# A change to a kernel

A Trainium2 kernel in Tile. Each change is traced through the code before it is run; then its result is given, and at the end why.

## The inputs

From the reference program:

~~~python
D_MODEL = 1024
BATCH = 1
SEQ = 512
DEPTH = 2
N_MIXERS = 2
N_A_LAYERS = (DEPTH + 1) // 2
N_B_LAYERS = DEPTH // 2
SSM_GROUP = 16
SSM_GROUPS = D_MODEL // SSM_GROUP
SSM_STATE = 64
N_DIR = 2
DT_MIN = 1e-3
DT_MAX = 1e-1
CONV_WIDTH = 3
MEM_LEN = 256
XATTN_HEADS = 4
XATTN_HEAD_DIM = D_MODEL // XATTN_HEADS
D_FF = 4 * D_MODEL
EPS = 1e-6
kernel_name = "hybrid_s5_shortconv_encoder"
~~~

The reference program's inputs, by name, type and shape:

~~~text
x: float32 [1, 512, 1024]
mem: float32 [1, 256, 1024]
norm_mix: float32 [2, 1024]
norm_xattn: float32 [2, 1024]
norm_mem: float32 [2, 1024]
norm_ffn: float32 [2, 1024]
norm_final: float32 [1024]
a_w_in: float32 [1, 1024, 1024]
a_lambda_re: float32 [1, 2, 64, 64]
a_lambda_im: float32 [1, 2, 64, 64]
a_log_dt: float32 [1, 2, 64]
a_b_re: float32 [1, 2, 64, 64, 16]
a_b_im: float32 [1, 2, 64, 64, 16]
a_c_re: float32 [1, 2, 64, 16, 64]
a_c_im: float32 [1, 2, 64, 16, 64]
a_d: float32 [1, 64, 16]
a_w_glu: float32 [1, 1024, 1024]
a_w_out: float32 [1, 1024, 1024]
b_w_in: float32 [1, 1024, 3072]
b_conv_w: float32 [1, 3, 1024]
b_w_out: float32 [1, 1024, 1024]
x_w_q: float32 [2, 1024, 1024]
x_w_kv: float32 [2, 1024, 2048]
x_w_o: float32 [2, 1024, 1024]
f_w1: float32 [2, 1024, 4096]
f_w2: float32 [2, 4096, 1024]
~~~

## The kernel

This version passes the check below.

~~~python
import math
from contextlib import ExitStack
import numpy as np
import concourse.bacc
import concourse.bass as bass
import concourse.tile as tile
from concourse import mybir
from concourse._compat import with_exitstack
from concourse.bass_utils import run_bass_kernel_spmd
F32 = mybir.dt.float32
F32R = mybir.dt.float32r
I32 = mybir.dt.int32
AF = mybir.ActivationFunctionType
ALU = mybir.AluOpType
AX = mybir.AxisListType
P = 128
S = 512
D = 1024
KT = D // P
ML = 256
NH = 4
FF = 4096
G = 64
T = 8
NC = S // T
EPS = 1e-6
MAGIC = 1.5 * 2.0**23
OFF_G = 0
OFF_CONV = 72
OFF_D = 96
OFF_PAT = 112
OFF_LRE = 128
OFF_LIM = 192
OFF_LDT = 256
OFF_ID = 320
NSM = 448
NPG = 30
@with_exitstack
def tile_encoder(ctx, tc, xT, xN, memT, memN, small, b_re, b_im, c_re, c_im, a_w_in, a_w_glu,
                 a_w_out, b_w_in, b_w_out, x_w_q, x_w_kv, x_w_o, f_w1, f_w2, out):
    nc = tc.nc
    v = nc.vector
    act = nc.scalar
    pe = nc.tensor
    cpool = ctx.enter_context(tc.tile_pool(name="cpool", bufs=1))
    rpool = ctx.enter_context(tc.tile_pool(name="rpool", bufs=2))
    bpool = ctx.enter_context(tc.tile_pool(name="bpool", bufs=1))
    stpool = ctx.enter_context(tc.tile_pool(name="stpool", bufs=2))
    pgpool = ctx.enter_context(tc.tile_pool(name="pgpool", bufs=NPG))
    pspool = ctx.enter_context(tc.tile_pool(name="pspool", bufs=6, space=bass.MemoryType.PSUM))
    psfill = ctx.enter_context(tc.tile_pool(name="psfill", bufs=2, space=bass.MemoryType.PSUM))
    dpool = ctx.enter_context(tc.tile_pool(name="dpool", bufs=1, space=bass.MemoryType.DRAM))
    s5 = ExitStack()
    s5pool = s5.enter_context(tc.tile_pool(name="s5pool", bufs=1, reuse_waits="tile"))
    uid = [0]
    def nm(s):
        uid[0] += 1
        return f"{s}_{uid[0]}"
    def page(shape, dt=F32, name="pg"):
        return pgpool.tile([P] + list(shape), dt, tag="pg", name=nm(name))
    def bank(shape, name="ps"):
        return pspool.tile([P] + list(shape), F32, tag="ps", name=nm(name))
    def fbank(shape, name="pf"):
        return psfill.tile([P] + list(shape), F32, tag="pf", name=nm(name))
    sm = cpool.tile([P, NSM], F32, name="sm")
    nc.sync.dma_start(out=sm, in_=small)
    ident = sm[:, OFF_ID:OFF_ID + P]
    ones = cpool.tile([P, P], F32, name="ones")
    nc.gpsimd.memset(ones, 1.0)
    epsb = cpool.tile([P, 1], F32, name="epsb")
    nc.gpsimd.memset(epsb, EPS)
    warm = cpool.tile([P, 1], F32, name="warm")
    act.activation(warm, epsb, AF.Sqrt)
    def gain(vec, k):
        o = OFF_G + vec * KT + k
        return sm[:, o:o + 1]
    G_MIX, G_XATT, G_MEM, G_FFN, G_FIN = 0, 2, 4, 6, 8
    def wblock(w, c0, k0=0):
        return w[k0 * P:(k0 + KT) * P, c0:c0 + 256].rearrange("(k p) m -> p k m", p=P)
    def stage_load(src, eng=None):
        st = stpool.tile([P, KT, 256], F32, tag="st", name=nm("st"))
        (eng or nc.sync).dma_start(out=st, in_=src)
        return st
    stream = []
    for w in (a_w_glu, a_w_out, x_w_q[0], x_w_o[0]):
        stream += [wblock(w, 256 * i) for i in range(4)]
    def mlp_blocks(l):
        r = []
        for q in range(4):
            r += [wblock(f_w1[l], q * 1024 + 256 * i) for i in range(4)]
            r += [wblock(f_w2[l], 256 * i, 8 * q) for i in range(4)]
        return r
    stream += mlp_blocks(0)
    for i in range(4):
        for part in (0, 2, 1):
            stream.append(wblock(b_w_in, part * 1024 + 256 * i))
    stream += [wblock(x_w_kv[1], 256 * i) for i in range(8)]
    for w in (b_w_out, x_w_q[1], x_w_o[1]):
        stream += [wblock(w, 256 * i) for i in range(4)]
    stream += mlp_blocks(1)
    loaded = []
    split = []
    pos = {"dma": 0, "split": 0, "use": 0}
    def pump_dma(ahead):
        while pos["dma"] < len(stream) and pos["dma"] - pos["split"] < ahead:
            loaded.append(stage_load(stream[pos["dma"]]))
            pos["dma"] += 1
    def pump_split(ahead):
        while pos["split"] < pos["dma"] and pos["split"] - pos["use"] < ahead:
            st = loaded[pos["split"]]
            tiles = []
            for half in range(2):
                src = st[:, 4 * half:4 * half + 4, :]
                hi = page([4, 256], F32R, "wh")
                lo = page([4, 256], F32R, "wl")
                act.copy(hi, src)
                v.tensor_tensor(out=lo, in0=src, in1=hi, op=ALU.subtract)
                tiles.append((hi, lo))
            split.append(tiles)
            pos["split"] += 1
    def pump(ahead=2):
        pump_dma(2)
        pump_split(ahead)
        pump_dma(2)
    def next_block():
        if pos["use"] >= pos["split"]:
            pump_dma(2)
            pump_split(1)
        t = split[pos["use"]]
        pos["use"] += 1
        return t
    def wsl(t, k, m, lo):
        return t[k // 4][lo][:, k % 4, m * P:(m + 1) * P]
    def mm3(ps, wh, wl, xh, xl, start, stop):
        pe.matmul(ps, lhsT=wh, rhs=xh, start=start, stop=False)
        pe.matmul(ps, lhsT=wh, rhs=xl, start=False, stop=False)
        pe.matmul(ps, lhsT=wl, rhs=xh, start=False, stop=stop)
    def lin_block(xs, hooks=None):
        t = next_block()
        ps = [bank([S], "lin") for _ in range(2)]
        for k in range(KT):
            if hooks and k in hooks:
                for f in hooks[k]:
                    f()
            xh, xl = xs(k)
            for m in range(2):
                mm3(ps[m], wsl(t, k, m, 0), wsl(t, k, m, 1), xh, xl, k == 0, k == KT - 1)
        return ps
    class Act2:
        def __init__(self, name):
            self.name = name
            self.h = {}
            self.l = {}
        def need(self, k):
            if k // 2 not in self.h:
                self.h[k // 2] = page([2, S], F32R, self.name + "h")
                self.l[k // 2] = page([2, S], F32R, self.name + "l")
        def hi(self, k):
            self.need(k)
            return self.h[k // 2][:, k % 2, :]
        def lo(self, k):
            self.need(k)
            return self.l[k // 2][:, k % 2, :]
        def __call__(self, k):
            return self.hi(k), self.lo(k)
    def split_to(a, k, src, from_act=True):
        if from_act:
            act.copy(a.hi(k), src)
        else:
            v.tensor_copy(a.hi(k), src)
        v.tensor_tensor(out=a.lo(k), in0=src, in1=a.hi(k), op=ALU.subtract)
    class Stats:
        def __init__(self):
            self.acc = None
        def add(self, hk, first):
            sq = tmp("sq")
            act.activation(sq, hk, AF.Square)
            if first:
                self.first = sq
            elif self.acc is None:
                self.acc = rpool.tile([P, S], F32, tag="acc", name=nm("acc"), bufs=1)
                v.tensor_tensor(out=self.acc, in0=sq, in1=self.first, op=ALU.add)
            else:
                v.tensor_tensor(out=self.acc, in0=self.acc, in1=sq, op=ALU.add)
        def sum(self):
            ps = bank([S], "nsum")
            pe.matmul(ps, lhsT=ones, rhs=self.acc, start=True, stop=True)
            return ps
    def rstd_of(ps):
        r = rpool.tile([P, S], F32, tag="rs", name=nm("rs"))
        act.activation(r, ps, AF.Sqrt, scale=1.0 / D, bias=epsb)
        v.reciprocal(r, r)
        return r
    def r2_of(ps):
        r = rpool.tile([P, S], F32, tag="rs", name=nm("r2"))
        v.tensor_scalar(out=r, in0=ps, scalar1=1.0 / D, scalar2=EPS, op0=ALU.mult, op1=ALU.add)
        v.reciprocal(r, r)
        return r
    man = ExitStack()
    man.enter_context(tc.manual_schedule())
    hn = []
    xbig = bpool.tile([P, 2 * KT, S], F32, tag="big", name="xbig")
    win = [stpool.tile([P, KT, 256], F32, tag="st", name=nm("st"))]
    w0 = wblock(a_w_in, 0)
    for kp in range(4):
        xp = xbig[:, 2 * kp:2 * kp + 2, :]
        nc.sync.dma_start(out=xp, in_=xT[256 * kp:256 * kp + 256, :].rearrange("(k p) n -> p k n", p=P))
        nc.sync.dma_start(out=win[0][:, 2 * kp:2 * kp + 2, :], in_=w0[:, 2 * kp:2 * kp + 2, :])
        hn.append(xp)
    bf = [page([G, 16], F32, "bf") for _ in range(2)]
    nc.sync.dma_start(out=bf[0], in_=b_re)
    nc.sync.dma_start(out=bf[1], in_=b_im)
    win.append(stage_load(wblock(a_w_in, 256)))
    xn = [xbig[:, KT + 2 * i:KT + 2 * i + 2, :].rearrange("p a n -> p (a n)") for i in range(4)]
    for i in range(4):
        nc.sync.dma_start(out=xn[i], in_=xN[P * i:P * i + P, :])
    cf = []
    def c_load():
        for src in (c_re, c_im):
            cf.append(page([G, 16], F32, "cf"))
            nc.sync.dma_start(out=cf[-1], in_=src)
        cf.append(page([G, 16], F32, "cs"))
    for k in range(KT):
        xk = hn[k // 2][:, k % 2, :]
        act.activation(xk, xk, AF.Copy, scale=gain(G_MIX, k))
    def token_rstd(srcs, dst):
        n = len(srcs)
        ss = s5pool.tile([P, n], F32, name=nm("ss"))
        for i in range(n):
            act.activation(srcs[i], srcs[i], AF.Square, accum_out=ss[:, i:i + 1])
        act.activation(ss, ss, AF.Sqrt, scale=1.0 / D, bias=epsb)
        def rest():
            v.reciprocal(ss, ss)
            dg = page([n, P], F32, "dg")
            for i in range(n):
                act.activation(dg[:, i, :], ident, AF.Copy, scale=ss[:, i:i + 1])
            ps = fbank([n, P], "rb")
            pe.matmul(ps, lhsT=ones, rhs=dg, start=True, stop=True)
            act.copy(dst, ps.rearrange("p n q -> p (n q)"))
        return rest
    def sm64(o):
        return sm[:, o:o + G]
    lre, lim, ldt = sm64(OFF_LRE), sm64(OFF_LIM), sm64(OFF_LDT)
    tabp = [page([1024], F32, "tab") for _ in range(5)]
    tn = [0]
    def t64(n=1):
        i = tn[0]
        if (i % 1024) + 64 * n > 1024:
            i = (i // 1024 + 1) * 1024
        tn[0] = i + 64 * n
        return tabp[i // 1024][:, i % 1024:i % 1024 + 64 * n]
    def tt(o, a, b, op):
        v.tensor_tensor(out=o, in0=a, in1=b, op=op)
    def ts(o, a, s1, op0, s2=None, op1=None):
        if s2 is None:
            v.tensor_scalar(out=o, in0=a, scalar1=s1, scalar2=None, op0=op0)
        else:
            v.tensor_scalar(out=o, in0=a, scalar1=s1, scalar2=s2, op0=op0, op1=op1)
    def stt(o, a, s, b, op0, op1):
        v.scalar_tensor_tensor(out=o, in0=a, scalar=s, in1=b, op0=op0, op1=op1)
    def rint(o, a, mul):
        ts(o, a, mul, ALU.mult, MAGIC, ALU.add)
        ts(o, o, -MAGIC, ALU.add)
    def exp_ops(o, x):
        xc, n, r, acc = t64(), t64(), t64(), t64()
        ni = t64().bitcast(I32)
        cs = [1.0 / math.factorial(k) for k in range(9)]
        ops = [lambda: ts(xc, x, 88.5, ALU.min, -87.0, ALU.max),
               lambda: ts(n, xc, 1.0 / math.log(2.0), ALU.mult, MAGIC, ALU.add),
               lambda: ts(n, n, -MAGIC, ALU.add),
               lambda: stt(r, n, -0.693359375, xc, ALU.mult, ALU.add),
               lambda: stt(r, n, 2.12194440e-4, r, ALU.mult, ALU.add),
               lambda: ts(n, n, 127.0, ALU.add, float(2**23), ALU.mult),
               lambda: ts(acc, r, cs[8], ALU.mult),
               lambda: v.tensor_copy(ni, n)]
        for k in range(7, 0, -1):
            ops.append(lambda k=k: stt(acc, acc, cs[k], r, ALU.add, ALU.mult))
        ops.append(lambda: stt(o, acc, 1.0, ni.bitcast(F32), ALU.add, ALU.mult))
        return ops
    def merge(*lists):
        lists = [list(x) for x in lists]
        while any(lists):
            for x in lists:
                if x:
                    x.pop(0)()
    dt, den, t0, zr, zi, er = t64(), t64(), t64(), t64(), t64(), t64()
    merge(exp_ops(dt, ldt),
          [lambda: tt(den, lre, lre, ALU.mult), lambda: tt(t0, lim, lim, ALU.mult),
           lambda: tt(den, den, t0, ALU.add), lambda: v.reciprocal(den, den)])
    tt(zr, lre, dt, ALU.mult)
    tt(zi, lim, dt, ALU.mult)
    kk, rr, hh, z2 = t64(), t64(), t64(), t64()
    sn, cs_ = t64(), t64()
    scoef = [(-1.0) ** i / math.factorial(2 * i + 1) for i in range(8)]
    ccoef = [(-1.0) ** i / math.factorial(2 * i) for i in range(9)]
    trig = [lambda: ts(kk, zi, 1.0 / math.pi, ALU.mult, MAGIC, ALU.add),
            lambda: ts(kk, kk, -MAGIC, ALU.add)]
    for c in (3.140625, 0.0009670257568359375, 6.2771141529083251953e-7, 1.2154201256553420762e-10):
        trig.append(lambda c=c: stt(rr, kk, -c, zi if c > 3 else rr, ALU.mult, ALU.add))
    trig.append(lambda: tt(z2, rr, rr, ALU.mult))
    sign = [lambda: ts(hh, kk, 0.5, ALU.mult, MAGIC, ALU.add), lambda: ts(hh, hh, -MAGIC, ALU.add),
            lambda: stt(hh, hh, -2.0, kk, ALU.mult, ALU.add), lambda: tt(hh, hh, hh, ALU.mult),
            lambda: ts(hh, hh, -2.0, ALU.mult, 1.0, ALU.add)]
    sin_ops = [lambda: ts(sn, z2, scoef[7], ALU.mult)]
    cos_ops = [lambda: ts(cs_, z2, ccoef[8], ALU.mult)]
    for i in range(7, 0, -1):
        if i < 7:
            sin_ops.append(lambda i=i: stt(sn, sn, scoef[i], z2, ALU.add, ALU.mult))
        cos_ops.append(lambda i=i: stt(cs_, cs_, ccoef[i], z2, ALU.add, ALU.mult))
    sin_ops.append(lambda: stt(sn, sn, 1.0, rr, ALU.add, ALU.mult))
    eo = exp_ops(er, zr)
    merge(trig, eo[:9])
    merge(sin_ops, cos_ops, eo[9:], sign)
    tt(er, er, hh, ALU.mult)
    pw = [t64(9).rearrange("p (k g) -> p k g", k=9) for _ in range(2)]
    nc.gpsimd.memset(pw[0][:, 0, :], 1.0)
    nc.gpsimd.memset(pw[1][:, 0, :], 0.0)
    stt(pw[0][:, 1, :], cs_, 1.0, er, ALU.add, ALU.mult)
    tt(pw[1][:, 1, :], sn, er, ALU.mult)
    def bc(a, n):
        return a.unsqueeze(1).to_broadcast([P, n, G])
    def cmul_ops(dst, a, b, n, u):
        br, bi = bc(b[0], n), bc(b[1], n)
        return [lambda: tt(dst[0], a[0], br, ALU.mult), lambda: tt(u[0], a[1], bi, ALU.mult),
                lambda: tt(dst[1], a[0], bi, ALU.mult), lambda: tt(u[1], a[1], br, ALU.mult),
                lambda: tt(dst[0], dst[0], u[0], ALU.subtract), lambda: tt(dst[1], dst[1], u[1], ALU.add)]
    u8 = [t64(8).rearrange("p (k g) -> p k g", k=8) for _ in range(2)]
    def un(a, b):
        return [x[:, a:b, :] for x in u8]
    def pk(a, b):
        return [x[:, a:b, :] for x in pw]
    def p1(k):
        return [x[:, k, :] for x in pw]
    nr, t1, t2, t3 = t64(), t64(), t64(), t64()
    fr, fi = t64(), t64()
    are, aim = p1(1)
    f_ops = [lambda: ts(nr, are, -1.0, ALU.add), lambda: tt(t1, aim, lim, ALU.mult),
             lambda: tt(t2, aim, lre, ALU.mult), lambda: tt(t0, nr, lre, ALU.mult),
             lambda: tt(t3, nr, lim, ALU.mult), lambda: tt(fr, t0, t1, ALU.add),
             lambda: tt(fi, t2, t3, ALU.subtract), lambda: tt(fr, fr, den, ALU.mult),
             lambda: tt(fi, fi, den, ALU.mult)]
    merge(cmul_ops(pk(2, 3), pk(1, 2), p1(1), 1, un(0, 1)), f_ops)
    merge(cmul_ops(pk(3, 5), pk(1, 3), p1(2), 2, un(0, 2)))
    merge(cmul_ops(pk(5, 9), pk(1, 5), p1(4), 4, un(0, 4)))
    fm = [page([8, G], F32, "fm") for _ in range(2)]
    merge(cmul_ops(fm, pk(0, 8), [fr, fi], 8, u8))
    es = page([2, G, 8], F32, "es")
    es2 = page([2, G, 8], F32, "es2")
    eq = page([2, G, 8], F32, "eq")
    eq2 = [rpool.tile([P, G, 8], F32, tag="rs", name=nm("eq2")),
           rpool.tile([P, G, 8], F32, tag="acc", name=nm("eq2"), bufs=1)]
    for i in range(2):
        act.copy(es[0:64, i], fm[i][0:64, ::-1, :].rearrange("p k g -> p g k"))
        v.tensor_copy(es[64:128, i], fm[i][64:128].rearrange("p k g -> p g k"))
    bs = page([G, 16], F32, "bs")
    tt(bs, bf[0], bf[1], ALU.add)
    tt(es2[:, 0], es[:, 1], es[:, 0], ALU.subtract)
    tt(es2[:, 1], es[:, 0], es[:, 1], ALU.add)
    rstd = rpool.tile([P, S], F32, tag="rs", name=nm("rs"))
    x_rest = token_rstd(xn, rstd)
    a1 = cpool.tile([P, 2, G], F32, name="a1")
    a2 = cpool.tile([P, 2, G], F32, name="a2")
    dd = s5pool.tile([P, 16, 16], F32, name="dd")
    def late_tables():
        act.copy(a1[:, 0, :], pw[0][:, 8, :])
        act.copy(a1[:, 1, :], pw[0][:, 8, :])
        act.mul(a2[:, 0, :], pw[1][:, 8, :], -1.0)
        act.copy(a2[:, 1, :], pw[1][:, 8, :])
        for i in range(2):
            act.copy(eq[0:64, i], pw[i][0:64, 1:9, :].rearrange("p k g -> p g k"))
            act.copy(eq[64:128, i], pw[i][64:128, 8:0:-1, :].rearrange("p k g -> p g k"))
    def q_tables():
        tt(dd, sm[:, OFF_D:OFF_D + 16].unsqueeze(2).to_broadcast([P, 16, 16]),
           sm[:, OFF_PAT:OFF_PAT + 16].unsqueeze(1).to_broadcast([P, 16, 16]), ALU.mult)
        tt(eq2[0], eq[:, 1], eq[:, 0], ALU.subtract)
        tt(eq2[1], eq[:, 0], eq[:, 1], ALU.add)
        tt(cf[2], cf[0], cf[1], ALU.add)
    bb = s5pool.tile([P, 2, 65 * 16], F32, name="bb")
    nc.gpsimd.memset(bb[:, :, 64 * 16:], 0.0)
    estate = bpool.tile([P, NC, 2, G], F32, tag="big", name="estate")
    def gen_ops(b, X, xs, E, E2, flip, name):
        g0 = 8 * b
        shape = [8, 8, 16] if flip else [8, 16, 8]
        r0, r1 = [page(shape, F32, name) for _ in range(2)]
        u = page(shape, F32, "gt")
        def bx(a):
            return a[:, g0:g0 + 8, :].unsqueeze(2 if flip else 3).to_broadcast([P] + shape)
        def be(a):
            return a[:, g0:g0 + 8, :].unsqueeze(3 if flip else 2).to_broadcast([P] + shape)
        M, A, B = ALU.mult, ALU.add, ALU.subtract
        d, s_ = be(E2[0]), be(E2[1])
        ops = [(u, bx(xs), be(E[:, 0]), M), (r0, bx(X[1]), d if flip else s_, M),
               (r1, bx(X[0]), s_ if flip else d, M)]
        if flip:
            ops += [(r0, u, r0, A), (r1, u, r1, B)]
        else:
            ops += [(r0, u, r0, B), (r1, u, r1, A)]
        return [r0, r1], ops
    def run_ops(ops):
        for o, a, b_, op in ops:
            tt(o, a, b_, op)
    sfT = {}
    def sf_gen(b):
        res, ops = gen_ops(b, bf, bs, es, [es2[:, 0], es2[:, 1]], False, "sfT")
        run_ops(ops)
        sfT[b] = res
    def bb_copy(b):
        res = sfT[b]
        for ri in range(2):
            o = bb[:, ri, 128 * b:128 * b + 128].rearrange("p (g h) -> p g h", g=8)
            act.copy(o[0:64], res[ri][0:64, :, :, 7])
            act.copy(o[64:128], res[ri][64:128, :, :, 0])
    sf = {}
    def sf_transpose(b):
        outp = []
        for ri in range(2):
            pg = page([8, P], F32, "sf")
            for hb in range(2):
                ps = bank([4, P], "tr")
                for i in range(4):
                    g = 4 * hb + i
                    pe.transpose(ps[:, i, :], sfT[b][ri][:, g].rearrange("p h j -> p (h j)"), ident)
                act.copy(pg[:, 4 * hb:4 * hb + 4, :], ps)
            outp.append(pg)
        sf[b] = outp
    U = {}
    def s_mats(b):
        for ri in range(2):
            ps = bank([NC, 8], "ps_s")
            for g in range(8):
                u = U[b // 2][:, 8 * (b % 2) + g, :]
                for r in range(2):
                    rs = slice(64 * r, 64 * r + 64)
                    pe.matmul(ps[rs, :, g], lhsT=sf[b][ri][:, g, rs], rhs=u[:, ::-1] if r else u,
                              start=True, stop=True)
            act.copy(estate[:, :, ri, 8 * b:8 * b + 8], ps)
    Q = {}
    def q_ops(b):
        res, ops = gen_ops(b, cf, cf[2], eq, eq2, True, "Q")
        Q[b] = res
        return ops
    wd = dpool.tile([4, 4, P, 240], F32, name="wd")
    ud = dpool.tile([D, S], F32, name="ud")
    def strips(t16, fill):
        ps0, ps1 = bank([4, T, 16], "w0"), bank([4, T, 16], "w1")
        for gq in range(4):
            for ri in range(2):
                for q in range(4):
                    g = 16 * t16 + 4 * gq + q
                    for r in range(2):
                        ps = (ps0, ps1)[r]
                        rs = slice(64 * r, 64 * r + 64)
                        pe.matmul(ps[32 * q:32 * q + 32, gq, 1:T, :].rearrange("p t h -> p (t h)"),
                                  lhsT=bb[rs, ri, 16 * g:16 * g + 32],
                                  rhs=Q[g // 8][ri][rs, g % 8, r:r + T - 1].rearrange("p t h -> p (t h)"),
                                  start=(ri == 0), stop=(ri == 1))
            for ri in range(2):
                for q in range(4):
                    g = 16 * t16 + 4 * gq + q
                    pe.matmul(ps0[32 * q:32 * q + 32, gq, 0, :], lhsT=bb[:, ri, 16 * g:16 * g + 32],
                              rhs=cf[ri][:, g, :], start=(ri == 0), stop=False)
            for q in range(4):
                pe.matmul(ps0[32 * q:32 * q + 32, gq, 0, :], lhsT=ident[:, 32 * q:32 * q + 32],
                          rhs=dd[:, 4 * t16 + gq, :], start=False, stop=True)
            kvp(fill)
        wt = page([4, 15, 16], F32, "wt")
        act.copy(wt[:, :, 7:15, :], ps0)
        act.copy(wt[:, :, 0:7, :], ps1[:, :, 1:T, :])
        nc.sync.dma_start(out=wd[t16].rearrange("q p n -> p q n"), in_=wt.rearrange("p q i h -> p q (i h)"))
        mt = s5pool.tile([P, 16, P], F32, tag="mt", name=nm("mt"), bufs=2)
        src = wd[t16].rearrange("a (q h) n -> h (a q) n", q=4)
        for j in range(8):
            nc.sync.dma_start(out=mt[j:P:8], in_=src[0:16, :, (7 - j) * 16:(7 - j) * 16 + 128])
        return mt
    yps = {}
    def y_intra(i):
        yps[i] = [(fbank if i == 3 else bank)([4, P], "y") for _ in range(2)]
        for g in range(8):
            for b2 in range(2):
                pe.matmul(yps[i][g // 4][64 * b2:64 * b2 + 64, g % 4, :], lhsT=U[i][:, 8 * b2 + g, :],
                          rhs=mts[i][:, 8 * b2 + g, :], start=(g % 4 == 0), stop=False)
    def y_carry(i):
        for g in range(8):
            for ri in range(2):
                for b2 in range(2):
                    pe.matmul(yps[i][g // 4][64 * b2:64 * b2 + 64, g % 4, :], lhsT=pts[2 * i + b2][:, ri, g, :],
                              rhs=Q[2 * i + b2][ri][:, g].rearrange("p t h -> p (t h)"),
                              start=False, stop=(ri == 1 and g % 4 == 3))
    def scan_ops():
        for s in range(1, NC):
            xp = estate[:, s - 1]
            x = estate[:, s]
            t1_ = s5pool.tile([P, 2, G], F32, tag="sc1", name=nm("sc1"))
            t2_ = s5pool.tile([P, 2, G], F32, tag="sc2", name=nm("sc2"))
            yield (t1_, xp, a1, ALU.mult)
            yield (t2_, xp[:, ::-1, :], a2, ALU.mult)
            yield (x, x, t1_, ALU.add)
            yield (x, x, t2_, ALU.add)
    mn = {}
    def mem_load():
        mp = [page([4, ML], F32, "mem") for _ in range(2)]
        for i in range(2):
            nc.sync.dma_start(out=mp[i], in_=memT[512 * i:512 * i + 512, :].rearrange("(k p) n -> p k n", p=P))
        return mp
    def mem_rows():
        r = [page([D], F32, "memN") for _ in range(2)]
        for i in range(2):
            nc.sync.dma_start(out=r[i], in_=memN[P * i:P * i + P, :])
        return r
    rm = cpool.tile([P, ML], F32, name="rmem")
    def mem_scale(mp, rm, layer):
        for k in range(KT):
            stt(mp[k // 4][:, k % 4, :], mp[k // 4][:, k % 4, :], gain(G_MEM + layer, k), rm,
                ALU.mult, ALU.mult)
    K0, V0 = {}, {}
    def kv0_gen(mp):
        for i in range(8):
            st = kvst[i]
            ps = fbank([2, ML], "kv")
            for m in range(2):
                for k in range(KT):
                    mk, ms = mp[k // 4][:, k % 4, :], slice(m * P, (m + 1) * P)
                    if i < 4:
                        pe.matmul(ps[:, m, :], lhsT=st[:, k, ms], rhs=mk, start=(k == 0), stop=(k == KT - 1))
                    else:
                        pe.matmul(ps[:, m, :], lhsT=mk[:, ms], rhs=st[:, k, :], start=(k == 0),
                                  stop=(k == KT - 1))
                    if m < 1 or k < KT - 1:
                        yield
            if i % 2 == 0:
                if i < 4:
                    K0[i // 2] = page([4, ML], F32, "K0")
                else:
                    V0[(i - 4) // 2] = page([2, 512], F32, "V0")
            if i < 4:
                act.copy(K0[i // 2][:, 2 * (i % 2):2 * (i % 2) + 2, :], ps)
            else:
                j = i - 4
                act.copy(V0[j // 2][:, :, 256 * (j % 2):256 * (j % 2) + 256], ps)
            if i + 2 < 8:
                kv_load(i + 2)
            yield
    SE = 42
    def p_part(b, s0, s1, engs):
        for ri in range(2):
            e = estate[:, s0:s1, ri, 8 * b:8 * b + 8].rearrange("p s g -> p g s")
            engs[0](pts[b][0:64, ri, :, s0 + 1:s1 + 1], e[0:64])
            lo, hi = NC - 1 - s1, NC - 1 - s0
            engs[1](pts[b][64:128, ri, :, lo:hi], e[64:128, :, ::-1])
    def p_tile(b):
        pt = page([2, 8, NC], F32, "pt")
        nc.gpsimd.memset(pt[0:64, :, :, 0:1], 0.0)
        nc.gpsimd.memset(pt[64:128, :, :, NC - 1:NC], 0.0)
        pts[b] = pt
    def p_early(b):
        p_tile(b)
        p_part(b, 0, SE, (act.copy, act.copy))
    def p_copy(b):
        if b in pts:
            p_part(b, SE, NC - 1, (v.tensor_copy, act.copy))
        else:
            p_tile(b)
            p_part(b, 0, NC - 1, (v.tensor_copy, act.copy))
    ups = {}
    def win_mm(i, ms=(0, 1)):
        for k, m in [(k, m) for k in range(KT) for m in ms]:
            if (i, m) not in ups:
                ups[i, m] = bank([S], "u")
            pe.matmul(ups[i, m], lhsT=win[i][:, k, m * P:(m + 1) * P], rhs=hn[k // 2][:, k % 2, :],
                      start=(k == 0), stop=(k == KT - 1))
    def u_evac(i):
        ut = page([2, S], F32, "ut")
        for m in range(2):
            tt(ut[:, m, :], ups[i, m], rstd, ALU.mult)
        nc.sync.dma_start(out=ud[256 * i:256 * i + 256, :].rearrange("(m p) n -> p m n", p=P), in_=ut)
        U[i] = page([16, NC], F32, "U")
        nc.sync.dma_start(out=U[i], in_=ud[256 * i:256 * i + 256, :].rearrange(
            "(g h) (j c) -> (h j) g c", g=16, j=8))
    kvst = {}
    def kv_load(i):
        kvst[i] = stage_load(wblock(x_w_kv[0], 256 * i), None if i < 2 else act)
    kv_it = None
    def kvp(n):
        for _ in range(n):
            next(kv_it, None)
    def sf_step(b):
        sf_gen(b)
        bb_copy(b)
    mts = {}
    pts = {}
    win_mm(0)
    win.append(stage_load(wblock(a_w_in, 512)))
    win_mm(1)
    mr = mem_rows()
    mp = mem_load()
    sf_step(0)
    x_rest()
    sf_step(1)
    late_tables()
    u_evac(0)
    win.append(stage_load(wblock(a_w_in, 768)))
    win_mm(2, (0,))
    sf_transpose(0)
    sf_transpose(1)
    m_rest = token_rstd(mr, rm)
    sf_step(2)
    u_evac(1)
    win_mm(2, (1,))
    win_mm(3, (0,))
    sf_step(3)
    m_rest()
    u_evac(2)
    sf_step(4)
    win_mm(3, (1,))
    c_load()
    kv_load(0)
    kv_load(1)
    sf_transpose(2)
    sf_step(5)
    sf_transpose(3)
    s_mats(0)
    s_mats(1)
    mem_scale(mp, rm, 0)
    act.mul(cf[1], cf[1], -1.0)
    u_evac(3)
    sf_step(6)
    sf_transpose(4)
    s_mats(2)
    s_mats(3)
    sf_step(7)
    sf_transpose(5)
    s_mats(4)
    sf_transpose(6)
    s_mats(5)
    sf_transpose(7)
    s_mats(6)
    s_mats(7)
    q_tables()
    for b in range(4):
        run_ops(q_ops(b))
    kv_it = kv0_gen(mp)
    sc = list(scan_ops())
    ns = [0]
    def scan_run(n, extra=()):
        extra = list(extra)
        for i in range(n):
            for j in range(4):
                tt(*sc[ns[0]])
                ns[0] += 1
                if j >= 2 and extra:
                    tt(*extra.pop(0))
        run_ops(extra)
    mts[0] = strips(0, 2)
    scan_run(3, q_ops(4))
    mts[1] = strips(1, 2)
    kvp(4)
    scan_run(3, q_ops(5))
    y_intra(0)
    kvp(8)
    mts[2] = strips(2, 2)
    scan_run(3, q_ops(6))
    kvp(8)
    scan_run(3, q_ops(7))
    y_intra(1)
    kvp(8)
    mts[3] = strips(3, 2)
    scan_run(3)
    scan_run(8)
    kvp(16)
    y_intra(2)
    scan_run(20)
    kvp(16)
    for b in range(4):
        p_early(b)
    kvp(48)
    scan_run(63 - 43)
    zf = []
    z = Act2("zs")
    def y_evac(i):
        yt = page([T, 8, 16], F32, "yt")
        for q in range(2):
            o = yt[:, :, 4 * q:4 * q + 4, :]
            src = yps[i][q].rearrange("p g (t h) -> p t g h", t=T)
            if q == 0:
                act.copy(o, src)
            else:
                v.tensor_copy(o, src)
        return yt
    zps = {}
    def z_rows(i, yt):
        zps[i] = [bank([4, P], "zT") for _ in range(2)]
        for q in range(2):
            for t in range(4):
                pe.transpose(zps[i][q][:, t, :], yt[:, 4 * q + t].rearrange("p g h -> p (g h)"), ident)
    def z_gelu(i):
        z.need(2 * i)
        zf.append(page([2, S], F32, "z"))
        for q in range(2):
            c = slice(256 * q, 256 * q + 256)
            act.activation(zf[i][:, :, c].rearrange("p b (t c) -> p t b c", t=4),
                           zps[i][q].rearrange("p t (b c) -> p t b c", b=2), AF.Gelu_apprx_tanh)
            v.tensor_copy(z.h[i][:, :, c], zf[i][:, :, c])
            tt(z.l[i][:, :, c], zf[i][:, :, c], z.h[i][:, :, c], ALU.subtract)
    y_intra(3)
    p_copy(0)
    p_copy(1)
    act.activation(warm, epsb, AF.Gelu_apprx_tanh)
    y_carry(0)
    for b in range(2, 6):
        p_copy(b)
    yt = y_evac(0)
    y_carry(1)
    p_copy(6)
    p_copy(7)
    for i in range(1, 4):
        z_rows(i - 1, yt)
        yt = y_evac(i)
        if i < 3:
            y_carry(i + 1)
        z_gelu(i - 1)
        if i == 2:
            pump_dma(2)
            pump_split(1)
    glu0 = lin_block(z, {2: [lambda: z_rows(3, yt), lambda: z_gelu(3)]})
    pump_dma(2)
    man.close()
    s5.close()
    tpool = ctx.enter_context(tc.tile_pool(name="tpool", bufs=8, reuse_waits="tile"))
    spool = ctx.enter_context(tc.tile_pool(name="spool", bufs=8, reuse_waits="tile"))
    def tmp(name, shape=(S,)):
        return tpool.tile([P] + list(shape), F32, tag="t", name=nm(name))
    h = []
    for kp in range(4):
        hp = page([2, S], F32, "h")
        nc.sync.dma_start(out=hp, in_=xT[256 * kp:256 * kp + 256, :].rearrange("(k p) n -> p k n", p=P))
        h.append(hp)
    def hk(k):
        return h[k // 2][:, k % 2, :]
    def norm_feed(k, st, a, vec):
        if a is not None:
            act.activation(a.hi(k), hk(k), AF.Copy, scale=gain(vec, k))
            stt(a.lo(k), hk(k), gain(vec, k), a.hi(k), ALU.mult, ALU.subtract)
        st.add(hk(k), k == 0)
    z2 = Act2("z2")
    for i in range(4):
        ps = lin_block(z) if i else glu0
        pump()
        for m in range(2):
            k = 2 * i + m
            sg = tmp("sg")
            act.activation(sg, ps[m], AF.Sigmoid)
            tt(sg, sg, zf[i][:, m, :], ALU.mult)
            split_to(z2, k, sg)
    def residual_linear(xs, vec, hooks=None):
        a = Act2("hn")
        st = Stats()
        for i in range(4):
            ps = lin_block(xs, hooks if i == 0 else None)
            pump()
            for m in range(2):
                k = 2 * i + m
                tt(hk(k), ps[m], hk(k), ALU.add)
                norm_feed(k, st, a, vec)
        return a, st
    hnA, st = residual_linear(z2, G_XATT)
    def kv_tiles():
        kv = bpool.tile([P, 4, 2048], F32R, tag="big", name=nm("kv"))
        kh = [kv[:, i, :].rearrange("p (k n) -> p k n", k=KT) for i in range(2)]
        vh = [kv[:, 2 + i, :].rearrange("p (m n) -> p m n", m=2) for i in range(2)]
        return kh, vh
    def attention(hn_, st, kh, vh, vec):
        qa = Act2("q")
        oa = Act2("o")
        probs = {}
        pts = {}
        rs = [None]
        def q_block(n):
            ps = lin_block(hn_)
            if n == 0:
                rs[0] = rstd_of(st.sum())
            pump()
            for m in range(2):
                qt = tmp("qt")
                tt(qt, ps[m], rs[0], ALU.mult)
                split_to(qa, 2 * n + m, qt)
        def scores(n):
            for hb in range(2):
                ps = bank([2, ML], "sc")
                for i in range(2):
                    tk = slice((2 * hb + i) * P, (2 * hb + i + 1) * P)
                    for kk_ in range(2):
                        k = 2 * n + kk_
                        mm3(ps[:, i, :], qa.hi(k)[:, tk], qa.lo(k)[:, tk], kh[0][:, k, :], kh[1][:, k, :],
                            kk_ == 0, kk_ == 1)
                mx = spool.tile([P, 2], F32, tag="mx", name=nm("mx"))
                v.tensor_reduce(out=mx, in_=ps, axis=AX.X, op=ALU.max)
                ts(mx, mx, -1.0 / 16.0, ALU.mult)
                pr = tmp("pr", (2, ML))
                sums = spool.tile([P, 2], F32, tag="sums", name=nm("sums"))
                for i in range(2):
                    act.activation(pr[:, i, :], ps[:, i, :], AF.Exp, scale=1.0 / 16.0, bias=mx[:, i:i + 1],
                                   accum_out=sums[:, i:i + 1])
                v.reciprocal(sums, sums)
                for i in range(2):
                    ts(pr[:, i, :], pr[:, i, :], sums[:, i:i + 1], ALU.mult)
                probs[n, hb] = pr
        def transposes(n):
            ph, pl = page([2, S], F32R, "ph"), page([2, S], F32R, "pl")
            for mt in range(2):
                ps = bank([S], "pT")
                for tq in range(4):
                    pe.transpose(ps[:, tq * P:(tq + 1) * P], probs[n, tq // 2][:, tq % 2, mt * P:(mt + 1) * P],
                                 ident)
                act.copy(ph[:, mt, :], ps)
                tt(pl[:, mt, :], ps, ph[:, mt, :], ALU.subtract)
            pts[n] = (ph, pl)
        def o_block(n):
            ph, pl = pts[n]
            for dti in range(2):
                ps = bank([S], "o")
                c = slice(256 * n + P * dti, 256 * n + P * dti + P)
                for mt in range(2):
                    mm3(ps, vh[0][:, mt, c], vh[1][:, mt, c], ph[:, mt, :], pl[:, mt, :], mt == 0, mt == 1)
                split_to(oa, 2 * n + dti, ps)
        q_block(0)
        q_block(1)
        scores(0)
        q_block(2)
        scores(1)
        transposes(0)
        q_block(3)
        scores(2)
        o_block(0)
        transposes(1)
        scores(3)
        o_block(1)
        transposes(2)
        hooks = {2: [lambda: o_block(2)], 3: [lambda: transposes(3)], 5: [lambda: o_block(3)]}
        return residual_linear(oa, vec, hooks)
    kh, vh = kv_tiles()
    for i in range(2):
        act.copy(kh[0][:, 4 * i:4 * i + 4, :], K0[i])
        tt(kh[1][:, 4 * i:4 * i + 4, :], K0[i], kh[0][:, 4 * i:4 * i + 4, :], ALU.subtract)
        c = slice(512 * i, 512 * i + 512)
        act.copy(vh[0][:, :, c], V0[i])
        tt(vh[1][:, :, c], V0[i], vh[0][:, :, c], ALU.subtract)
    hnF, st = attention(hnA, st, kh, vh, G_FFN)
    def mlp(hn_, st, vec, last):
        a = None if last else Act2("hn")
        st2 = Stats()
        r2 = None
        for q in range(4):
            md = bpool.tile([P, KT, 2, S], F32R, tag="big", name=nm("mid"))
            for i in range(4):
                ps = lin_block(hn_)
                if r2 is None:
                    r2 = r2_of(st.sum())
                pump()
                for m in range(2):
                    k = 2 * i + m
                    r_ = tmp("relu")
                    act.activation(r_, ps[m], AF.Relu)
                    tt(r_, r_, ps[m], ALU.mult)
                    act.copy(md[:, k, 0, :], r_)
                    tt(md[:, k, 1, :], r_, md[:, k, 0, :], ALU.subtract)
            for i in range(4):
                if last and q == 3 and i == 3:
                    with tc.manual_schedule():
                        finish(md, r2, st2)
                    break
                ps = lin_block(lambda k: (md[:, k, 0, :], md[:, k, 1, :]))
                pump()
                for m in range(2):
                    k = 2 * i + m
                    t_ = tmp("mo")
                    tt(t_, ps[m], r2, ALU.mult)
                    tt(hk(k), hk(k), t_, ALU.add)
                    if q == 3:
                        norm_feed(k, st2, a, vec)
        return a, st2
    def finish(md, r2, st):
        t = next_block()
        warm = spool.tile([P, 1], F32, tag="warm", name=nm("warm"))
        act.activation(warm, st.acc[:, 0:1], AF.Sqrt)
        class Half:
            def __init__(self, n):
                self.c = slice(256 * n, 256 * n + 256)
                self.ps = [bank([256], "lin") for _ in range(2)]
                self.sq = tmp("sq", (2, 256))
            def mm(self, m, hooks):
                for k in range(KT):
                    for f in hooks.get(k, ()):
                        f()
                    mm3(self.ps[m], wsl(t, k, m, 0), wsl(t, k, m, 1), md[:, k, 0, self.c], md[:, k, 1, self.c],
                        k == 0, k == KT - 1)
            def add(self, m):
                hp = h[3][:, m, self.c]
                t_ = tmp("mo", (256,))
                tt(t_, self.ps[m], r2[:, self.c], ALU.mult)
                tt(hp, hp, t_, ALU.add)
                act.activation(self.sq[:, m, :], hp, AF.Square)
            def with_acc(self):
                tt(self.sq[:, 0, :], self.sq[:, 0, :], st.acc[:, self.c], ALU.add)
            def sums(self, m):
                if m == 0:
                    self.tot = bank([2], "tsum")
                for tk in range(2):
                    pe.matmul(self.tot[:, tk:tk + 1], lhsT=self.sq[:, m, P * tk:P * tk + P], rhs=ones[:, 0:1],
                              start=m + tk == 0, stop=m + tk == 2)
            def scale(self):
                rt = spool.tile([P, 2], F32, tag="fin", name=nm("rt"))
                act.activation(rt, self.tot, AF.Sqrt, scale=1.0 / D, bias=epsb)
                v.reciprocal(rt, rt)
                self.dg = tmp("dg", (2, P))
                act.activation(self.dg[:, 0, :], ident, AF.Copy, scale=rt[:, 0:1])
                ts(self.dg[:, 1, :], ident, rt[:, 1:2], ALU.mult)
            def spread(self):
                self.rstd = bank([256], "rstd")
                pe.matmul(self.rstd, lhsT=ones, rhs=self.dg.rearrange("p a b -> p (a b)"), start=True, stop=True)
            def emit(self, i):
                o = tmp("out", (2, 256))
                for m in range(2):
                    stt(o[:, m, :], h[i][:, m, self.c], gain(G_FIN, 2 * i + m), self.rstd, ALU.mult, ALU.mult)
                (nc.sync if i % 2 == 0 else act).dma_start(
                    out=out[256 * i:256 * i + 256, self.c].rearrange("(k p) n -> p k n", p=P), in_=o)
        a, b = Half(0), Half(1)
        a.mm(0, {})
        a.add(0)
        a.with_acc()
        a.mm(1, {})
        a.add(1)
        b.mm(0, {3: [lambda: a.sums(0)], 5: [lambda: a.sums(1), a.scale]})
        b.add(0)
        b.mm(1, {1: [a.spread, lambda: a.emit(0), b.with_acc, lambda: a.emit(1)], 6: [lambda: b.sums(0)]})
        b.add(1)
        a.emit(2)
        b.sums(1)
        b.scale()
        a.emit(3)
        b.spread()
        for i in range(4):
            b.emit(i)
    hnB, st = mlp(hnF, st, G_MIX + 1, False)
    cz = Act2("cz")
    r2 = None
    mp = mem_load()
    for i in range(4):
        psb = lin_block(hnB)
        if r2 is None:
            r2 = r2_of(st.sum())
            rstd = rpool.tile([P, S], F32, tag="rs", name=nm("rs"))
            act.activation(rstd, r2, AF.Sqrt)
        pump()
        gb = []
        for m in range(2):
            t_ = tmp("gb")
            tt(t_, psb[m], r2, ALU.mult)
            gb.append(t_)
        psv = lin_block(hnB)
        pump()
        cv = []
        for m in range(2):
            k = 2 * i + m
            zt = gb[m]
            tt(zt, psv[m], zt, ALU.mult)
            ct = tmp("ct")
            wv = [sm[:, OFF_CONV + 3 * k + j:OFF_CONV + 3 * k + j + 1] for j in range(3)]
            act.activation(ct, zt, AF.Copy, scale=wv[1])
            stt(ct[:, 64:512], zt[:, 0:448], wv[0], ct[:, 64:512], ALU.mult, ALU.add)
            stt(ct[:, 1:64], zt[:, 448:511], wv[0], ct[:, 1:64], ALU.mult, ALU.add)
            stt(ct[:, 0:448], zt[:, 64:512], wv[2], ct[:, 0:448], ALU.mult, ALU.add)
            stt(ct[:, 448:511], zt[:, 1:64], wv[2], ct[:, 448:511], ALU.mult, ALU.add)
            tt(ct, ct, rstd, ALU.mult)
            cv.append(ct)
        psc = lin_block(hnB)
        pump()
        for m in range(2):
            tt(cv[m], psc[m], cv[m], ALU.mult)
            split_to(cz, 2 * i + m, cv[m])
        if i == 1:
            mem_scale(mp, rm, 1)
            mh = [page([4, ML], F32R, "mh") for _ in range(2)]
            ml_ = [page([4, ML], F32R, "ml") for _ in range(2)]
            for j in range(2):
                act.copy(mh[j], mp[j])
                tt(ml_[j], mp[j], mh[j], ALU.subtract)
    kh, vh = kv_tiles()
    for i in range(8):
        t = next_block()
        ps = bank([2, ML], "kv1")
        for m in range(2):
            for k in range(KT):
                xh, xl = mh[k // 4][:, k % 4, :], ml_[k // 4][:, k % 4, :]
                if i < 4:
                    mm3(ps[:, m, :], wsl(t, k, m, 0), wsl(t, k, m, 1), xh, xl, k == 0, k == KT - 1)
                else:
                    mc = slice(m * P, m * P + P)
                    mm3(ps[:, m, :], xh[:, mc], xl[:, mc], t[k // 4][0][:, k % 4, :], t[k // 4][1][:, k % 4, :],
                        k == 0, k == KT - 1)
        pump()
        if i < 4:
            dh, dl = kh[0][:, 2 * i:2 * i + 2, :], kh[1][:, 2 * i:2 * i + 2, :]
        else:
            c = slice(256 * (i - 4), 256 * (i - 4) + 256)
            dh, dl = vh[0][:, :, c], vh[1][:, :, c]
        act.copy(dh, ps)
        tt(dl, ps, dh, ALU.subtract)
    hnA, st = residual_linear(cz, G_XATT + 1)
    hnF, st = attention(hnA, st, kh, vh, G_FFN + 1)
    mlp(hnF, st, None, True)
_INS = ("xT", "xN", "memT", "memN", "small", "b_re", "b_im", "c_re", "c_im", "a_w_in", "a_w_glu", "a_w_out",
        "b_w_in", "b_w_out", "x_w_q", "x_w_kv", "x_w_o", "f_w1", "f_w2")
def _layout(i):
    f = np.float32
    a = {k: np.asarray(x) for k, x in i.items()}
    xT = a["x"][0].reshape(NC, T, D).transpose(2, 1, 0).reshape(D, S)
    memT = a["mem"][0].T
    small = np.zeros((P, NSM), f)
    vecs = [a["norm_mix"][0], a["norm_mix"][1], a["norm_xattn"][0], a["norm_xattn"][1],
            a["norm_mem"][0], a["norm_mem"][1], a["norm_ffn"][0], a["norm_ffn"][1], a["norm_final"]]
    for n, w in enumerate(vecs):
        small[:, OFF_G + n * KT:OFF_G + (n + 1) * KT] = w.reshape(KT, P).T
    small[:, OFF_CONV:OFF_CONV + 24] = a["b_conv_w"][0].reshape(3, KT, P).transpose(2, 1, 0).reshape(P, 24)
    dd = a["a_d"][0].reshape(16, 4, 16)
    for q in range(4):
        small[32 * q:32 * q + 16, OFF_D:OFF_D + 16] = dd[:, q, :].T
        small[32 * q:32 * q + 16, OFF_PAT:OFF_PAT + 16] = np.eye(16, dtype=f)
    small[:, OFF_LRE:OFF_LRE + G] = a["a_lambda_re"][0].transpose(0, 2, 1).reshape(P, G)
    small[:, OFF_LIM:OFF_LIM + G] = a["a_lambda_im"][0].transpose(0, 2, 1).reshape(P, G)
    small[:, OFF_LDT:OFF_LDT + G] = np.broadcast_to(a["a_log_dt"][0][:, None, :], (2, 64, G)).reshape(P, G)
    small[:, OFF_ID:OFF_ID + P] = np.eye(P, dtype=f)
    r = {"xT": xT, "xN": xT.T, "memT": memT, "memN": a["mem"][0], "small": small}
    for n in ("b_re", "b_im"):
        r[n] = a["a_" + n][0].transpose(0, 2, 1, 3).reshape(P, G * 16)
    for n in ("c_re", "c_im"):
        r[n] = a["a_" + n][0].transpose(0, 3, 1, 2).reshape(P, G * 16)
    for n in ("a_w_in", "a_w_glu", "a_w_out", "b_w_in", "b_w_out"):
        r[n] = a[n][0]
    for n in ("x_w_q", "x_w_kv", "x_w_o", "f_w1", "f_w2"):
        r[n] = a[n]
    return [np.ascontiguousarray(r[n], dtype=f) for n in _INS]
def kernel(**inputs):
    arrays = _layout(inputs)
    nc = concourse.bacc.Bacc("TRN2", target_bir_lowering=False, num_devices=1)
    aps = [nc.dram_tensor(f"in_{n}_dram", a.shape, mybir.dt.from_np(a.dtype), kind="ExternalInput").ap()
           for n, a in zip(_INS, arrays)]
    out = nc.dram_tensor("out_0_dram", (D, S), F32, kind="ExternalOutput").ap()
    with tile.TileContext(nc) as tc:
        tile_encoder(tc, *aps, out)
    feed = {f"in_{n}_dram": a for n, a in zip(_INS, arrays)}
    res = run_bass_kernel_spmd(nc, [feed], core_ids=[0])
    o = np.asarray(res.results[0]["out_0_dram"])
    return o.reshape(D, T, NC).transpose(2, 1, 0).reshape(1, S, D)
~~~

## The check

Each version is built for the chip and then run in the instruction-level simulator with its race detector on. The run must end, and the outputs must be finite and agree with the reference within bounds. A version can fail by a data race, a semaphore race, a deadlock, NaN or inf, wrong values, a read of memory that it has not written, or a refusal by the build. The simulator fills memory that was never written with NaN and refuses most reads of bytes that still belong to an earlier tile. Tile gives a tile its slot at its first write; tiles of one tag take their slots in the order in which the code first writes them, while other ready work may be reordered; a deadlock over slots is found when the kernel is built.

## Change 1, to the kernel above

~~~diff
--- before.py
+++ after.py
@@ -378,6 +378,7 @@
     bb = s5pool.tile([P, 2, 65 * 16], F32, name="bb")
     nc.gpsimd.memset(bb[:, :, 64 * 16:], 0.0)
     estate = bpool.tile([P, NC, 2, G], F32, tag="big", name="estate")
+    nc.gpsimd.memset(estate[:, 0], 0.0)
     def gen_ops(b, X, xs, E, E2, flip, name):
         g0 = 8 * b
         shape = [8, 8, 16] if flip else [8, 16, 8]
@@ -433,7 +434,7 @@
                     rs = slice(64 * r, 64 * r + 64)
                     pe.matmul(ps[rs, :, g], lhsT=sf[b][ri][:, g, rs], rhs=u[:, ::-1] if r else u,
                               start=True, stop=True)
-            act.copy(estate[:, :, ri, 8 * b:8 * b + 8], ps)
+            act.copy(estate[:, 1:NC, ri, 8 * b:8 * b + 8], ps[:, 0:NC - 1, :])
     Q = {}
     def q_ops(b):
         res, ops = gen_ops(b, cf, cf[2], eq, eq2, True, "Q")
@@ -480,14 +481,19 @@
                 pe.matmul(yps[i][g // 4][64 * b2:64 * b2 + 64, g % 4, :], lhsT=U[i][:, 8 * b2 + g, :],
                           rhs=mts[i][:, 8 * b2 + g, :], start=(g % 4 == 0), stop=False)
     def y_carry(i):
-        for g in range(8):
-            for ri in range(2):
+        for ph in range(4):
+            for g in range(4):
                 for b2 in range(2):
-                    pe.matmul(yps[i][g // 4][64 * b2:64 * b2 + 64, g % 4, :], lhsT=pts[2 * i + b2][:, ri, g, :],
-                              rhs=Q[2 * i + b2][ri][:, g].rearrange("p t h -> p (t h)"),
-                              start=False, stop=(ri == 1 and g % 4 == 3))
+                    for q in range(2):
+                        ri, r = ph // 2, (ph + q) % 2
+                        rs = slice(64 * r, 64 * r + 64)
+                        gl, b = 4 * q + g, 2 * i + b2
+                        e = pts[b][rs, ri, gl] if r else estate[rs, :, ri, 8 * b + gl]
+                        pe.matmul(yps[i][q][64 * b2:64 * b2 + 64, g, :], lhsT=e,
+                                  rhs=Q[b][ri][rs, gl].rearrange("p t h -> p (t h)"),
+                                  start=False, stop=(ph == 3 and g == 3))
     def scan_ops():
-        for s in range(1, NC):
+        for s in range(2, NC):
             xp = estate[:, s - 1]
             x = estate[:, s]
             t1_ = s5pool.tile([P, 2, G], F32, tag="sc1", name=nm("sc1"))
@@ -540,27 +546,12 @@
             if i + 2 < 8:
                 kv_load(i + 2)
             yield
-    SE = 42
-    def p_part(b, s0, s1, engs):
-        for ri in range(2):
-            e = estate[:, s0:s1, ri, 8 * b:8 * b + 8].rearrange("p s g -> p g s")
-            engs[0](pts[b][0:64, ri, :, s0 + 1:s1 + 1], e[0:64])
-            lo, hi = NC - 1 - s1, NC - 1 - s0
-            engs[1](pts[b][64:128, ri, :, lo:hi], e[64:128, :, ::-1])
-    def p_tile(b):
-        pt = page([2, 8, NC], F32, "pt")
-        nc.gpsimd.memset(pt[0:64, :, :, 0:1], 0.0)
-        nc.gpsimd.memset(pt[64:128, :, :, NC - 1:NC], 0.0)
-        pts[b] = pt
-    def p_early(b):
-        p_tile(b)
-        p_part(b, 0, SE, (act.copy, act.copy))
-    def p_copy(b):
-        if b in pts:
-            p_part(b, SE, NC - 1, (v.tensor_copy, act.copy))
-        else:
-            p_tile(b)
-            p_part(b, 0, NC - 1, (v.tensor_copy, act.copy))
+    pts = {}
+    def p_part(b, s0, s1, eng):
+        if b not in pts:
+            pts[b] = page([2, 8, NC], F32, "pt")
+        eng(pts[b][64:128, :, :, NC - s1:NC - s0],
+            estate[64:128, s0:s1, :, 8 * b:8 * b + 8].rearrange("p s r g -> p r g s")[:, :, :, ::-1])
     ups = {}
     def win_mm(i, ms=(0, 1)):
         for k, m in [(k, m) for k in range(KT) for m in ms]:
@@ -587,7 +578,6 @@
         sf_gen(b)
         bb_copy(b)
     mts = {}
-    pts = {}
     win_mm(0)
     win.append(stage_load(wblock(a_w_in, 512)))
     win_mm(1)
@@ -669,11 +659,14 @@
     kvp(16)
     y_intra(2)
     scan_run(20)
-    kvp(16)
-    for b in range(4):
-        p_early(b)
-    kvp(48)
-    scan_run(63 - 43)
+    kvp(20)
+    for b in range(8):
+        p_part(b, 0, 36, act.copy)
+    kvp(32)
+    for b in range(8):
+        p_part(b, 36, 52, act.copy)
+    act.activation(warm, epsb, AF.Gelu_apprx_tanh)
+    scan_run(62 - 43)
     zf = []
     z = Act2("zs")
     def y_evac(i):
@@ -702,26 +695,18 @@
             v.tensor_copy(z.h[i][:, :, c], zf[i][:, :, c])
             tt(z.l[i][:, :, c], zf[i][:, :, c], z.h[i][:, :, c], ALU.subtract)
     y_intra(3)
-    p_copy(0)
-    p_copy(1)
-    act.activation(warm, epsb, AF.Gelu_apprx_tanh)
+    pump_dma(2)
+    for b in range(8):
+        p_part(b, 52, NC, v.tensor_copy if b in (0, 2, 3) else act.copy)
+    pump_split(1)
     y_carry(0)
-    for b in range(2, 6):
-        p_copy(b)
     yt = y_evac(0)
-    y_carry(1)
-    p_copy(6)
-    p_copy(7)
     for i in range(1, 4):
+        y_carry(i)
         z_rows(i - 1, yt)
         yt = y_evac(i)
-        if i < 3:
-            y_carry(i + 1)
         z_gelu(i - 1)
-        if i == 2:
-            pump_dma(2)
-            pump_split(1)
-    glu0 = lin_block(z, {2: [lambda: z_rows(3, yt), lambda: z_gelu(3)]})
+    glu0 = lin_block(z, {4: [lambda: z_rows(3, yt), lambda: z_gelu(3)]})
     pump_dma(2)
     man.close()
     s5.close()
@@ -762,12 +747,19 @@
                 tt(hk(k), ps[m], hk(k), ALU.add)
                 norm_feed(k, st, a, vec)
         return a, st
-    hnA, st = residual_linear(z2, G_XATT)
     def kv_tiles():
         kv = bpool.tile([P, 4, 2048], F32R, tag="big", name=nm("kv"))
         kh = [kv[:, i, :].rearrange("p (k n) -> p k n", k=KT) for i in range(2)]
         vh = [kv[:, 2 + i, :].rearrange("p (m n) -> p m n", m=2) for i in range(2)]
         return kh, vh
+    kh, vh = kv_tiles()
+    for i in range(2):
+        act.copy(kh[0][:, 4 * i:4 * i + 4, :], K0[i])
+        tt(kh[1][:, 4 * i:4 * i + 4, :], K0[i], kh[0][:, 4 * i:4 * i + 4, :], ALU.subtract)
+        c = slice(512 * i, 512 * i + 512)
+        act.copy(vh[0][:, :, c], V0[i])
+        tt(vh[1][:, :, c], V0[i], vh[0][:, :, c], ALU.subtract)
+    hnA, st = residual_linear(z2, G_XATT)
     def attention(hn_, st, kh, vh, vec):
         qa = Act2("q")
         oa = Act2("o")
@@ -837,13 +829,6 @@
         transposes(2)
         hooks = {2: [lambda: o_block(2)], 3: [lambda: transposes(3)], 5: [lambda: o_block(3)]}
         return residual_linear(oa, vec, hooks)
-    kh, vh = kv_tiles()
-    for i in range(2):
-        act.copy(kh[0][:, 4 * i:4 * i + 4, :], K0[i])
-        tt(kh[1][:, 4 * i:4 * i + 4, :], K0[i], kh[0][:, 4 * i:4 * i + 4, :], ALU.subtract)
-        c = slice(512 * i, 512 * i + 512)
-        act.copy(vh[0][:, :, c], V0[i])
-        tt(vh[1][:, :, c], V0[i], vh[0][:, :, c], ALU.subtract)
     hnF, st = attention(hnA, st, kh, vh, G_FFN)
     def mlp(hn_, st, vec, last):
         a = None if last else Act2("hn")
~~~

### Trace

1. Hunks in order.
   - `estate` (tag `big`, bufs=1) gains a GpSimd memset of slot 0.
   - `s_mats` copies `ps[:, 0:NC - 1, :]` into `estate[:, 1:NC, ...]`.
   - `y_carry` is split into 64-row matmuls, with `estate` as the forward operand and `pts` as the backward one.
   - `scan_ops` starts at 2.
   - `p_part` replaces `p_tile`/`p_early`/`p_copy` and writes only partitions 64:128 of tag `pg`.
   - The `pts = {}` line moves.
   - The part copies are cut at 36 and 52, the Gelu warm-up moves, and the last scan run becomes `62-43`.
   - The tail order around `y_carry`, `pump_split` and the hook (now at 4) changes.
   - The `kv_tiles` block moves ahead of `residual_linear`.

2. Index shift. Slot s now holds the state before chunk s: slot 0 is zero and slot 1 is the raw S_0. The first scan trip, s=2, gives x[2] = S_1 + a·x[1]. Trip s=30 uses x[29], and the last, s=63, uses x[62]. Forward column c needs the state after chunk c-1, which is slot c. For backward, the old position of state s was NC-2-s; with s'=s+1 that is NC-1-s'. The new destination `NC - s1:NC - s0` with a reversed source puts slot s1-1 at NC-s1, which agrees. Slot 0 lands at column 63 as zero. The algebra is consistent.

3. Are the bytes read all written? `pts[b]` has partitions 0:64 unwritten, but `e = pts[b][rs, ri, gl] if r` reads only rs=64:128. The columns come from slots 0:36, 36:52 and 52:64, so all 64 are filled. Estate slot 0 comes from the memset and slots 1..63 from `s_mats` for all b. No unwritten read follows.

4. Does the early memset of `estate` block for ever? `estate` reuses the slot of `xbig`, whose readers `win_mm(0)` to `win_mm(3)` come later in the code. GpSimd therefore waits for `win_mm(3, (1,))`. The GpSimd work that `win_mm` or its companions need (`ones`, `epsb`, `pw`, the `bb` tail) precedes the memset, and the later `p_tile` memsets are gone. No PE instruction of `win_mm` needs GpSimd after that point, so only that queue stalls, and no cycle appears.

5. Row tiles and banks in `y_carry`. In ph=0, q=0 uses rows 0-63 into bank `yps[i][0]` and q=1 uses rows 64-127 into `yps[i][1]`; ph=1 swaps them. The Trainium skill's PSUM page says different row tiles must not write one bank at the same time. Inside a phase each bank sees one row tile. At the ph 0→1 edge, the last two matmuls write partitions 64-127 (b2=1) and the next two write 0-63 (b2=0), which are different quadrants. Four matmuls separate row tiles on one bank and quadrant. Start flags still come from `y_intra` at g%4==0, and `stop` falls on ph 3, g 3. This place holds.

6. Pages, NPG=30. kv steps used before the first part copies: four strips at 8 make 32, plus 4+8+8+8+16+20, giving 96, or six blocks of 16. Live pages are Q 16, U[3] 1, K0 2, V0[0] 1 and mem 2, which is 22. Eight `pts` pages make 30 exactly. `V0[1]`, first written after block i=6, is a 31st. Does that lock? The mem pages free after block i=7's matmuls. Those need `kvst[7]`, loaded at the end of block 5, and the other `pf` bank, whose copy was block 5's. Neither needs the `V0[1]` copy, so PE proceeds and releases two pages.

7. Then `pump_split(1)` wants 4 pages with Q 16, K0/V0 4 and pts 8 live (28, since U[3] goes after `y_intra(3)`). Its second half waits for `y_carry(0)`, whose inputs are all emitted earlier and do not use the split. `y_carry(0)` releases Q[0], Q[1], pts[0] and pts[1]. No cycle here either.

8. Scan progress against the part copies. The runs before them are 3+3+3+3+3+8+20 = 43, and `sc` holds 62 steps starting at s=2. After 43 steps the last finished slot is 44. Is `p_part(b, 0, 36, act.copy)` safe? It reads slots 0..35, so yes. Is `p_part(b, 36, 52, act.copy)`? It reads slots 36..51. The code between is only `kvp(32)`, which holds no scan step. `scan_run(62 - 43)` stands after this loop, and it is what writes slots 45..63.

9. What do slots 45..51 hold at that point? They hold what `s_mats` copied, the local S of one chunk with no carried term. Dependencies follow the order in which the code writes the accesses, so Tile makes the later scan adds wait for this read (write after read), not the reverse. The read is ordered and its bytes are written and finite, so it raises neither a race nor a NaN.

10. Are those columns rewritten later? The last copy is `p_part(b, 52, NC, ...)`, which fills columns 0..11. The columns for slots 45..51 are NC-1-s, that is 12..18, and nothing writes them again. `y_carry` then multiplies them with Q for all eight b, so the backward states of seven chunks of eight tokens lack the history. With DT_MIN 1e-3 to DT_MAX 1e-1 the carry across one chunk is mostly far from zero, so the lost term is large. The passing version read up to slot 41 early, with slots through 43 done.

11. Remaining places. The hook at 4 runs `z_gelu(3)` before k=6 reads z[3], and k=4,5 use z[2], emitted in the loop. The `kv_tiles` move follows estate's last reader in `y_carry(3)` and keeps the `big` order. The vector and scalar copies of 64 partitions with three free dims are ordinary SBUF operands.

12. Weighing: the slot waits of steps 4, 6 and 7 resolve without a cycle. The stale copy of slots 45..51 is certain on every schedule, silent until the comparison, and touches 56 of 512 tokens. The forecast is a finite output that disagrees with the reference.

Verdict before the run: it gives wrong values (chance of passing: 4 in 100).

### Result

The version failed with a data race.

~~~text
PsumBankConflict: PSUM bank conflict (core 0): PE WRITE(y_294_1486) and the earlier PE WRITE(y_294_1486) both use PSUM bank 0, partitions 0-31, and nothing orders them: the earlier instruction is PE instruction #1103 and engine PE is only synchronized with PE instructions through #1074. PSUM collision: two Tensor Engine matmuls from different row tiles (stationary operands at SBUF partitions 0 and 64, tiling mode 64x64) write the same PSUM bank quadrant (partitions 0-63 and 0-63) without ordering. The PE array runs different row tiles of one tiling mode concurrently; on trn2 this is NRT error 1004 (PSUM_COLLISION) at 4 or more fp32 columns per matmul and silently wrong sums at 1-2 columns.
Prior Instruction I-2243 :  PE Matmult out=[dt.float32@y_294_1486_set+384:[[512, 64], [1, 128]]] in=[dt.float32@Q_140_1010_set+384:[[1024, 64], [1, 128]], dt.float32@estate_255_set+3:[[8192, 64], [128, 64]]] start_tensor_calc=False stop_tensor_calc=False tile_size=(64, 64) tile_position=(0, 0) 
Current Instruction I-2247 :  PE Matmult out=[dt.float32@y_294_1486_set:[[512, 64], [1, 128]]] in=[dt.float32@Q_140_1010_set+65536:[[1024, 64], [1, 128]], dt.float32@pt_325_2055_set+65536:[[1024, 64], [1, 64]]] start_tensor_calc=False stop_tensor_calc=False tile_size=(64, 64) tile_position=(64, 0) 
~~~

## Trying a fix

Both instructions write `yps[0][0]`, partitions 0-63. The prior write, I-2243, is `ph=0, q=0, g=3, b2=0`: column 384, `estate`, row tile 0. The current one, I-2247, is `ph=1, q=0, g=0, b2=0`: column 0, `pts`, row tile 64. The four-matmul gap is no ordering; PE is synchronized only through #1074. Change 1's 64-row split of `y_carry` set this off. One bank may see only one row tile of that mode, and spare banks are lacking. So the backward product takes all 128 rows, with zeros in `pts` rows 0:64; forward stays on `estate`. `strips` already mixes such modes. Separately, steps 8 to 10 hold: after 43 scan steps slot 44 is final, yet slots to 51 are copied; eight steps must precede that copy.

~~~diff
--- before.py
+++ after.py
@@ -486,6 +486,6 @@
                 for b2 in range(2):
                     for q in range(2):
-                        ri, r = ph // 2, (ph + q) % 2
-                        rs = slice(64 * r, 64 * r + 64)
+                        ri, r = ph // 2, ph % 2
+                        rs = slice(0, 64 + 64 * r)
                         gl, b = 4 * q + g, 2 * i + b2
                         e = pts[b][rs, ri, gl] if r else estate[rs, :, ri, 8 * b + gl]
@@ -551,4 +551,5 @@
         if b not in pts:
             pts[b] = page([2, 8, NC], F32, "pt")
+            nc.gpsimd.memset(pts[b][0:64], 0.0)
         eng(pts[b][64:128, :, :, NC - s1:NC - s0],
             estate[64:128, s0:s1, :, 8 * b:8 * b + 8].rearrange("p s r g -> p r g s")[:, :, :, ::-1])
@@ -664,8 +665,9 @@
         p_part(b, 0, 36, act.copy)
     kvp(32)
+    scan_run(8)
     for b in range(8):
         p_part(b, 36, 52, act.copy)
     act.activation(warm, epsb, AF.Gelu_apprx_tanh)
-    scan_run(62 - 43)
+    scan_run(62 - 51)
     zf = []
     z = Act2("zs")
~~~

Only row tile 0 remains in the 64x64 mode; backward matmuls use 128 rows, and the zero half adds nothing. Scan steps are 43+8+11=62, so slot 52 is final before slots 36 to 51 are copied. Page count stays at 30 plus `V0[1]`, but GpSimd now makes the first write of each `pts` page. Remaining risk is a slot cycle or a checker objection to mixing 64-row and 128-row modes in one bank, both unlikely given `strips`. Chance of passing: 86 in 100.

The patched version passed the check.

The pass confirms that the collision is gone and the outputs agree; the patched version was not run on a chip. It cures the fault and gives up the 64-row backward half, with eight memsets added. No run tested the scan hunk alone.

"eight steps must precede that copy" is false: seven finish slot 51. "One bank may see only one row tile" is too strict: the rule is for one bank and quadrant, and holds only without a wait between the writes. The "four-matmul gap" has three matmuls in between.

## Why change 1 failed

The rule is in the message and on the Trainium skill's PSUM page: different row tiles of one tiling mode must not write one bank and quadrant at once, and software must order them. Disjoint columns do not help. Before the change, `y_carry` used `lhsT=pts[2 * i + b2][:, ri, g, :]` on all 128 rows, so it had no pair of row tiles.

A chip is at risk too, since nothing orders the two writes: where they overlap, the page reports error 1004 at four or more columns, and these matmuls write 128.

For the stale copy, the rule is that Tile keeps conflicting accesses in the order in which the code writes them, so a copy placed before a scan step that writes the same slot gets the value from before that step.

The trace in hindsight. Step 5 reached the place and quoted the right rule, then closed it with "Four matmuls separate row tiles on one bank and quadrant". The distance was taken for an order without a check. The Trainium skill's TensorE page says matmuls on different row groups run concurrently, about 4 ns apart, and that they start and end in program order, which does not keep them from overlapping, so a few issue slots prove nothing. The same bank changes row half at each of the three `ph` edges; stepping `(ph + q) % 2` for one `q` with no wait printed would have shown it.

Steps 8 to 10 hold on recount. That stale copy is a likely second fault, not run to its comparison. The patched version removes it with `scan_run(8)` before that copy. The ranking in step 12 failed because the collision had already been dismissed.

To carry over. When a change splits a matmul's contraction into row halves, follow each PSUM bank and quadrant through the loop: if its row half ever changes, look for a real wait between the two writes, because queue order and a few matmuls between them are not one.
